# A change to a kernel

A Trainium2 kernel in raw Bass. Each change is traced through the code before it is run; then its result is given, and at the end why.

## The inputs

From the reference program:

~~~python
D_MODEL = 1024
BATCH = 1
SEQ = 1024
DEPTH = 1
SSM_GROUP = 16
SSM_GROUPS = 32
SSM_WIDTH = SSM_GROUP * SSM_GROUPS
SSM_STATE = 64
HEAD_DIM = 64
HEADS_PER_GROUP = 8
ATTN_PATTERNS = ((128, 1), (512, 4), (2048, 16))
N_ATTN_GROUPS = 3
ATTN_WIDTH = HEADS_PER_GROUP * HEAD_DIM
QKV_WIDTH = N_ATTN_GROUPS * ATTN_WIDTH
QBLK = 128
IN_WIDTH = SSM_WIDTH + 3 * QKV_WIDTH + 2 * D_MODEL
SPLIT_POINTS = (SSM_WIDTH, SSM_WIDTH + QKV_WIDTH, SSM_WIDTH + 2 * QKV_WIDTH,
                SSM_WIDTH + 3 * QKV_WIDTH, SSM_WIDTH + 3 * QKV_WIDTH + D_MODEL)
N_EXPERTS = 64
TOP_K = 8
N_EXPERT_GROUPS = 8
TOPK_GROUPS = 4
EXPERT_HIDDEN = 256
SHARED_HIDDEN = 256
ROUTED_SCALE = 2.5
DISPATCH_BLK = 128
LN_EPS = 1e-5
DEEPNORM_ALPHA = (2 * DEPTH) ** 0.25
DEEPNORM_BETA = (8 * DEPTH) ** -0.25
kernel_name = "s5_dilated_attn_gated_moe_deepnorm"
~~~

The reference program's inputs, by name, type and shape:

~~~text
x: float32 [1, 1024, 1024]
w_in: float32 [1, 1024, 7168]
b_in: float32 [1, 7168]
ssm_lam_re: float32 [1, 32, 64]
ssm_lam_im: float32 [1, 32, 64]
ssm_log_dt: float32 [1, 32]
ssm_b_re: float32 [1, 32, 64, 16]
ssm_b_im: float32 [1, 32, 64, 16]
ssm_c_re: float32 [1, 32, 16, 64]
ssm_c_im: float32 [1, 32, 16, 64]
ssm_d: float32 [1, 32, 16]
w_glu: float32 [1, 512, 512]
w_br_ssm: float32 [1, 512, 1024]
w_br_attn: float32 [1, 512, 1024]
w_out: float32 [1, 1024, 1024]
ln1_g: float32 [1, 1024]
ln1_b: float32 [1, 1024]
router_w: float32 [1, 1024, 64]
router_bias: float32 [1, 64]
exp_w_gate: float32 [1, 64, 1024, 256]
exp_w_up: float32 [1, 64, 1024, 256]
exp_w_down: float32 [1, 64, 256, 1024]
sh_w_gate: float32 [1, 1024, 256]
sh_w_up: float32 [1, 1024, 256]
sh_w_down: float32 [1, 256, 1024]
ln2_g: float32 [1, 1024]
ln2_b: float32 [1, 1024]
~~~

## The kernel

This version passes the check below. Parts that the changes do not touch are left out, as marked.

~~~python
from contextlib import ExitStack
import numpy as np
import concourse.bass as bass
from concourse import mybir
F32 = mybir.dt.float32
F32R = mybir.dt.float32r
BF16 = mybir.dt.bfloat16
FP16 = mybir.dt.float16
I32 = mybir.dt.int32
ALU = mybir.AluOpType
ACT = mybir.ActivationFunctionType
AX = mybir.AxisListType
P = 128
D = 1024
L = 1024
KD = D // P
NT = L // P
SSM_W, SSM_C, SSM_G, SSM_N = 512, 16, 32, 64
PAIRS = SSM_G // 2
T = 8
NCH = L // T
KP0 = (T - 1) * SSM_C
# ... lines 23 to 25 left out
IN_W = SSM_W + 3 * QKV + 2 * D
C_Q, C_K, C_V, C_GS, C_GA = SSM_W, SSM_W + QKV, SSM_W + 2 * QKV, SSM_W + 3 * QKV, SSM_W + 3 * QKV + D
NB_COL = IN_W // P
ROW = DH + 2
NE, EH = 64, 256
# ... lines 31 to 37 left out
class Chain:
    def __init__(self, eng, sem):
        self.eng, self.sem, self.base, self.n = eng, sem, 0, 0
# ... lines 41 to 43 left out
    def sync(self):
        self.eng.wait_ge(self.sem, self.base + self.n)
    def do(self, ins):
        self(ins)
        self.sync()
    def loop(self, i, per_turn):
        self.before, self.n, self.per_turn = self.base + self.n, 0, per_turn
        self.base = self.before + i * per_turn
    def end_loop(self, turns):
        assert self.n == self.per_turn, (self.n, self.per_turn)
        self.base, self.n = self.before + turns * self.per_turn, 0
# ... lines 55 to 66 left out
    def sb(self, name, shape, dt=F32):
        return self.stack.enter_context(self.nc.sbuf_tensor(name, shape, dt))
    def ps(self, name, shape, dt=F32):
        return self.stack.enter_context(self.nc.psum_tensor(name, shape, dt))
    def sem(self, name):
        self.sems.append(self.nc.alloc_semaphore(name))
        return self.sems[-1]
def constants(nc, m):
    c = {}
    c["ident"] = m.sb("ident", [P, P])
# ... lines 77 to 88 stand in the diff
        ch.sync()
        ch.do(pool.tensor_scalar(odd, odd, 0.5, 0.0, ALU.mult, ALU.add))
        ch.do(pool.tensor_scalar(near, odd, ROUND, -ROUND, ALU.add, ALU.add))
# ... lines 92 to 99 stand in the diff
                              pattern=[[-1, P]], channel_multiplier=1))
        ch.sync()
        ch(pool.affine_select(out=band, in_=band, compare_op=ALU.is_ge, fill=-NEG, base=P,
                              pattern=[[-1, 2 * P]], channel_multiplier=1))
        ch.sync()
        pool.sem_inc(c["ready"], 1)
    return c, write
def s5_parameters(pool, sem, t, out):
    ch = Chain(pool, sem)
    free = iter(range(24))
    new = lambda: t["scratch"][:, next(free), :]
    dt, er, ph, a, b, c2, n = (new() for _ in range(7))
    bits = t["bits"][:, :]
    def ts(o, i, s1, s2, op0, op1):
        ch.do(pool.tensor_scalar(o, i, s1, s2, op0, op1))
# ... lines 115 to 124 stand in the diff
        ts(n, b, ROUND, -ROUND, ALU.add, ALU.add)
        ts(b, n, -0.693359375, 0.0, ALU.mult, ALU.add)
        tt(a, a, b, ALU.add)
        ts(b, n, 2.12194440e-4, 0.0, ALU.mult, ALU.add)
        tt(a, a, b, ALU.add)
        poly(b, a, [1 / 5040, 1 / 720, 1 / 120, 1 / 24, 1 / 6, 0.5, 1.0, 1.0])
        ts(c2, n, 127.0, 8388608.0, ALU.add, ALU.mult)
# ... lines 132 to 138 left out
    ts(n, ph, 1.0 / (2 * float(np.pi)), 0.0, ALU.mult, ALU.add)
    ts(n, n, ROUND, -ROUND, ALU.add, ALU.add)
    for part in (6.28125, 1.9350051879882812e-3, 3.0199159819e-7):
        ts(b, n, -part, 0.0, ALU.mult, ALU.add)
        tt(ph, ph, b, ALU.add)
    ts(ph, ph, 0.5, 0.0, ALU.mult, ALU.add)
# ... lines 145 to 152 left out
    ts(sn, sn, 2.0, 0.0, ALU.mult, ALU.add)
    tt(cs, b, b, ALU.mult)
    ts(cs, cs, -2.0, 1.0, ALU.mult, ALU.add)
    tt(lbr, er, cs, ALU.mult)
    tt(lbi, er, sn, ALU.mult)
    ts(m1, lbr, -1.0, 0.0, ALU.add, ALU.add)
# ... lines 159 to 182 left out
        ch(pool.tensor_copy(out["rpow_re"][:, :, j], pr[:, :, T - 1 - j]))
        ch(pool.tensor_copy(out["rpow_im"][:, :, j], pi[:, :, T - 1 - j]))
    for j, (src, sign) in enumerate(((pr, 1.0), (pr, 1.0), (pi, 1.0), (pi, -1.0))):
        ch(pool.tensor_scalar(out["scan_fac"][:, j // 2, (j % 2) * PAIRS:(j % 2 + 1) * PAIRS],
                              src[:, :, T], sign, 0.0, ALU.mult, ALU.add))
    ch.sync()
# ... lines 189 to 196 stand in the diff
        w_lo = a.sb("u_w_lo", [P, WR, SSM_W], F32R)
        bias_u = a.sb("bias_u", [P, SSM_W])
        bias_rows = a.sb("bias_rows", [NB_COL, P])
        u_tok = keep["u_tok"]
        lam_rows = a.sb("lam_rows", [PAIRS, 3, P])
        dt_rows = a.sb("dt_rows", [PAIRS, 2])
        lam_raw = a.sb("lam_raw", [P, 3, PAIRS])
        b_raw = a.sb("b_raw", [P, 2, PAIRS, SSM_C])
        b_bar = a.sb("b_bar", [P, 2, PAIRS, SSM_C])
        c_rows = a.sb("c_rows", [P, 2, 2, P])
        c_col = a.sb("c_col", [P, 2, PAIRS, SSM_C])
        c_pow = a.sb("c_pow", [P, 2, PAIRS, T + 1, SSM_C])
        prod = [keep["ut_all"][:, :], keep["states"][:, :, :, :].rearrange("p r a k -> p (r a k)")]
        scratch = a.sb("lam_scratch", [P, 24, PAIRS])
        bits = a.sb("lam_bits", [P, PAIRS], I32)
        rden = a.sb("rden", [P, PAIRS])
        par = {n: a.sb("s5_" + n, [P, PAIRS, w]) for n, w in
               (("pow_re", T + 1), ("pow_im", T + 1), ("rpow_re", T), ("rpow_im", T))}
        par |= {n: a.sb("s5_" + n, [P, PAIRS]) for n in ("fac_re", "fac_im")}
        par["scan_fac"] = keep["scan_fac"]
# ... lines 217 to 219 left out
        b_pad = a.sb("b_pad", [P, 4, 2, SSM_C])
        ut_stage = a.sb("ut_stage", [P, 4, P])
        wt_stage = a.sb("wt_stage", [P, 2, 2, P])
        k_resp = a.sb("k_resp", [SSM_C, SSM_G, P])
        zeros = a.sb("k_zeros", [SSM_C, (T - 1) * SSM_C])
# ... lines 225 to 231 stand in the diff
        x_turned, x_hi_made, x_lo_made = a.sem("x_turned"), a.sem("x_hi_made"), a.sem("x_lo_made")
        p_turned, p_copied = a.sem("p_turned"), a.sem("p_copied")
        w_hi_made, w_lo_made, w_used = a.sem("uw_hi_made"), a.sem("uw_lo_made"), a.sem("uw_used")
        u_done, u_evac = a.sem("u_done"), a.sem("u_evac")
        den_ready, rden_ready, par_ready = a.sem("den_ready"), a.sem("rden_ready"), a.sem("par_ready")
# ... lines 237 to 241 left out
        ident = cst["ident"]
        x_d = io["x"][0].rearrange("(p s) d -> p s d", s=NT)
        w_d = io["w_in"][0].rearrange("(q k) n -> q k n", k=KD)
        b_row = io["b_in"]
        TURNS = SSM_G // 4
        ps_ut = ps_u[:, 0].rearrange("p a (b c) -> p (a b) c", b=2)
# ... lines 248 to 253 stand in the diff
            half, k = divmod(n - WR, KD)
            if k == KD - 1 and half >= 0:
                act.wait_ge(u_done, 4 * (half + 1))
            elif half >= 0:
                act.wait_ge(w_used, (KD - 1) * half + k + 1)
            act.activation(w_hi[:, n % WR, :], w_raw[:, n % RAW, :], ACT.Copy).then_inc(w_hi_made, 1)
        def s5_inputs(dve, ch):
            dve.wait_ge(par_ready, 1)
            dve.wait_ge(ld_par, 16 * (2 + 8 + 1))
            fr, fi = (par[n][:, :].unsqueeze(2).broadcast_to((P, PAIRS, SSM_C)) for n in ("fac_re", "fac_im"))
            pb = [prod[j][:, 0:PAIRS * SSM_C].rearrange("p (a c) -> p a c", c=SSM_C) for j in range(2)]
            for part, op in enumerate((ALU.subtract, ALU.add)):
                ch(dve.tensor_tensor(pb[0], b_raw[:, part, :, :], fr, ALU.mult))
                ch.do(dve.tensor_tensor(pb[1], b_raw[:, 1 - part, :, :], fi, ALU.mult))
                ch.do(dve.tensor_tensor(b_bar[:, part, :, :], pb[0], pb[1], op))
        def s5_outputs(dve, ch, step):
            W4 = (P, PAIRS, T + 1, SSM_C)
            pp = [prod[j][:, 0:PAIRS * (T + 1) * SSM_C].rearrange("p (a t c) -> p a t c", t=T + 1, c=SSM_C) for j in range(2)]
            cc = [c_col[:, j, :, :].unsqueeze(2).broadcast_to(W4) for j in range(2)]
            power = [par[n][:, :, :].unsqueeze(3).broadcast_to(W4) for n in ("pow_re", "pow_im")]
# ... lines 274 to 284 left out
        with nc.Block() as block:
            @block.sync
            def _(sp):
                def load_w(n):
                    if n >= RAW:
# ... lines 290 to 300 stand in the diff
                sp.dma_start(scr["c_pow"], c_pow[:, :, :, :, :].rearrange("p a b c d -> p (a b c d)")).then_inc(stored, 16)
                sp.wait_ge(zero_ready, 1)
                sp.dma_start(scr["k_pad"][:, :, 0:KP0], zeros[:, :].unsqueeze(1).broadcast_to((SSM_C, SSM_G, KP0))).then_inc(stored, 16)
                sp.wait_ge(kd_ready, 1)
                sp.dma_start(scr["k_pad"][:, :, KP0:KP0 + P], k_resp[:, :, :]).then_inc(stored, 16)
                sp.wait_ge(stored, 48)
            @block.gpsimd
            def _(pool):
                cst["write"](pool)
                pool.memset(zeros[:, :], 0.0).then_inc(zero_ready, 1)
                pool.memset(b_pad[:, :, :, :], 0.0).then_inc(zero_ready, 1)
                pool.wait_ge(lam_copied, 4)
                t = {"raw": lam_raw, "scratch": scratch, "bits": bits, "rden": rden,
                     "den": None, "den_ready": den_ready, "rden_ready": rden_ready}
                s5_parameters(pool, pool_ch, t, par)
                pool.sem_inc(par_ready, 1)
                with pool.Fori(0, TURNS) as it:
                    pool.wait_ge(copied_u, it + 1)
                    pool.tensor_copy(keep["ut_all"][:, bass.ds(it * 512, 512)],
# ... lines 320 to 336 stand in the diff
                            pe.wait_ge(x_hi_made, n - 3)
# ... lines 338 to 351 stand in the diff
                    for s in range(4 * half, 4 * half + 4):
                        if half and k == 0:
                            pe.wait_ge(u_evac, s - 3)
                        ins = mm3(pe, ps_u[:, s % 4, :, :].rearrange("p a b -> p (a b)"), xT_hi[:, k, s:L:NT], xT_lo[:, k, s:L:NT],
                                  w_hi[:, n % WR, :], w_lo[:, n % WR, :], k == 0, k == KD - 1)
# ... lines 357 to 362 left out
                with pe.Fori(0, TURNS) as it:
                    pe.wait_ge(staged, it + 1)
                    for g in range(4):
                        pe.transpose(ps_ut[:, g, :], u_stage[:, g, :], ident[:, :])
                    for j in range(4):
                        ins = pe.transpose(ps_wt[:, j // 2, j % 2, :], w_stage[:, j // 2, j % 2, :], ident[:, :])
                    ins.then_inc(turned, 1)
                    pe.wait_ge(k_copied, it)
                    for g in range(4):
                        for part in range(2):
                            rhs = c_pow[:, part, bass.ds(2 * it + g // 2, 1), 0:T, :]
                            ins = pe.matmul(ps_k[0:SSM_C, g, :], b_pad[:, g, part, :],
# ... lines 375 to 386 left out
                                                start=True, stop=True)
                    ins.then_inc(v_done, 1)
            @block.scalar
            def _(act):
                act.dma_start(dt_rows[:, :], io["ssm_log_dt"][0].rearrange("(a g) -> a g", g=2)).then_inc(ld_dt, 16)
# ... lines 392 to 419 stand in the diff
                act.wait_ge(p_turned, 2)
                for j in range(4):
                    act.activation(c_col[:, j // 2, 8 * (j % 2):8 * (j % 2) + 8, :],
                                   ps_x[:, 2, P * j:P * j + P].rearrange("p (a c) -> p a c", c=SSM_C), ACT.Copy).then_inc(p_copied, 1)
                for n in range(WR, 2 * KD):
                    split_hi(act, n)
                with act.Fori(0, TURNS) as it:
# ... lines 427 to 429 left out
                    act.activation(ut_stage[:, :, :], ps_ut, ACT.Copy).then_inc(copied_u, 1)
                    act.activation(wt_stage[:, :, :, :], ps_wt, ACT.Copy).then_inc(copied_w, 1)
                    act.wait_ge(k_done, it + 1)
                    act.activation(k_resp[:, bass.ds(4 * it, 4), :], ps_k[0:SSM_C, :, :], ACT.Copy).then_inc(k_copied, 1)
            @block.vector
            def _(dve):
                ch = Chain(dve, dve_ch)
                def split_lo(n):
                    dve.wait_ge(w_hi_made, n + 1)
                    dve.tensor_tensor(w_lo[:, n % WR, :], w_raw[:, n % RAW, :], w_hi[:, n % WR, :].bitcast(F32),
                                      ALU.subtract).then_inc(w_lo_made, 1)
                def evacuate(s):
                    dve.wait_ge(u_done, s + 1)
                    dve.tensor_tensor(u_tok[:, s, :], ps_u[:, s % 4, :, :].rearrange("p a b -> p (a b)"), bias_u[:, :],
                                      ALU.add).then_inc(u_evac, 1)
                for n in range(2 * NT):
                    dve.wait_ge(x_hi_made, n + 1)
                    s, h = n // 2, n % 2
                    dve.tensor_tensor(xT_lo[:, 4 * h:4 * h + 4, s:L:NT], ps_x[:, n % 4, :].rearrange("p (k t) -> p k t", k=4),
                                      xT_hi[:, 4 * h:4 * h + 4, s:L:NT].bitcast(F32), ALU.subtract).then_inc(x_lo_made, 1)
                    if n == 4:
                        for k in range(WR):
                            split_lo(k)
                for n in range(WR, 2 * KD):
                    if n == KD + 1:
                        dve.wait_ge(ld_bias, 16)
                        for s in range(2):
                            evacuate(s)
                    split_lo(n)
                    if n == KD - 3:
                        dve.wait_ge(den_ready, 1)
                        dve.reciprocal(rden[:, :], scratch[:, 11, :]).then_inc(rden_ready, 1)
                    if n == KD + 1:
                        for s in range(2, 4):
                            evacuate(s)
                    if n == KD + 3:
                        s5_inputs(dve, ch)
                    if n > KD + 3:
# ... lines 468 to 474 left out
                def stage(it, first=False):
                    if not first:
                        dve.wait_ge(turned, it)
                    for j in range(2):
                        for n, (w, part) in enumerate((("re", 0), ("im", 1), ("re", 1), ("im", 0))):
                            power = par["rpow_" + w][:, bass.ds(2 * it + j, 1), :].rearrange("p o s -> p (o s)")
                            ins = dve.tensor_tensor(w_prod[:, n, j, :].rearrange("p (s c) -> p s c", s=T),
                                                    power.unsqueeze(2).broadcast_to((P, T, SSM_C)),
                                                    b_bar[:, part, bass.ds(2 * it + j, 1), :].broadcast_to((P, T, SSM_C)), ALU.mult)
# ... lines 484 to 499 left out
                def keep_states(it):
                    dve.wait_ge(v_done, it + 1)
                    dve.tensor_copy(keep["states"][:, :, bass.ds(2 * it, 2), 1:NCH + 1],
# ... lines 503 to 511 left out
                eye = ident[0:SSM_C, 0:SSM_C].unsqueeze(1).broadcast_to((SSM_C, SSM_G, SSM_C))
                ch.do(dve.tensor_tensor(d_row[:, :, :], d_row[:, :, :], eye, ALU.mult))
                dve.tensor_tensor(k_resp[:, :, 0:SSM_C], k_resp[:, :, 0:SSM_C], d_row[:, :, :],
                                  ALU.add).then_inc(kd_ready, 1)
def attention(nc, m, cst, io, xT_hi, xT_lo, keep, scr):
    with ExitStack() as stack:
        a = Memory(nc, stack)
        RAW, WR = 3, 2
        NBLK, NU, TURNS = 8, 16, NG * HP
        GU = NU * HP
        w_raw = a.sb("v_w_raw", [P, RAW, 512])
        w_hi = a.sb("v_w_hi", [P, WR, 512], F32R)
        w_lo = a.sb("v_w_lo", [P, WR, 512], F32R)
        bias_v = a.sb("bias_v", [P, 512])
        v_cur = keep["u_tok"]
# ... lines 527 to 536 left out
        scan_prod = a.sb("scan_prod", [P, 2, 2 * PAIRS])
# ... lines 538 to 540 left out
        ld_vw, ld_bv, v_done = [a.sem(f"ld_vw{j}") for j in range(RAW)], a.sem("ld_bv"), a.sem("v_done")
# ... lines 542 to 552 left out
        ident = cst["ident"]
# ... lines 554 to 569 left out
        def block_cols(g, blk, before=False):
# ... lines 571 to 588 left out
        def sp_load_v(sp, n):
            g, k = n // (2 * KD), n % KD
            if n >= RAW:
                sp.wait_ge(vw_lo_made, n - RAW + 1)
            sp.dma_start(w_raw[:, n % RAW, :], w_d[:, k, C_V + 512 * g:C_V + 512 * g + 512]).then_inc(ld_vw[n % RAW], 16)
        def sp_load_bias(sp, g):
            if g:
                sp.wait_ge(v_evac, NBLK * g)
            sp.dma_start(bias_v[:, :], b_d[:, C_V + 512 * g:C_V + 512 * g + 512].broadcast_to((P, 512))).then_inc(ld_bv, 16)
        def act_split_v(act, n):
            act.wait_ge(ld_vw[n % RAW], 16 * (n // RAW + 1))
            half, k = divmod(n - WR, KD)
# ... lines 601 to 604 left out
            act.activation(w_hi[:, n % WR, :], w_raw[:, n % RAW, :], ACT.Copy).then_inc(vw_hi_made, 1)
        def dve_split_v(dve, n):
            dve.wait_ge(vw_hi_made, n + 1)
            dve.tensor_tensor(w_lo[:, n % WR, :], w_raw[:, n % RAW, :], w_hi[:, n % WR, :].bitcast(F32),
# ... lines 609 to 616 left out
        def pe_v_step(pe, g, half, k, banks):
            n = 2 * KD * g + KD * half + k
            pe.wait_ge(vw_lo_made, n + 1)
            for bank in banks:
# ... lines 621 to 629 left out
                ins = mm3(pe, ps_st[:, bank, :], lhs[0], lhs[1], w_hi[:, n % WR, :], w_lo[:, n % WR, :], k == 0, k == KD - 1)
# ... lines 631 to 674 left out
        def act_split(act, n):
# ... lines 676 to 684 left out
            act.activation(qk_hi[which][:, :, :], raw_of(n), ACT.Copy, scale=1.0 if which else -LO).then_inc(qk_hi_made, 1)
# ... lines 686 to 708 left out
        def bias_of(which, h, rows):
            c = (C_Q, C_K)[which] // P + h
            return keep["bias_T"][rows, c:c + 1]
# ... lines 712 to 845 left out
        def act_turned(act, w):
# ... lines 847 to 850 left out
            act.activation(probs_T[:, 0, 0:n], ps_st[:, 2, 0:n], ACT.Copy).then_inc(tc_even, 1)
# ... lines 852 to 960 left out
def branch_outputs(nc, m, cst, io, keep, scr, ya_hi, ya_lo, y_tok):
    with ExitStack() as stack:
# ... lines 963 to 979 left out
        ident = cst["ident"]
# ... lines 981 to 983 left out
        with nc.Block() as block:
            @block.sync
            def _(sp):
                def operators(half):
# ... lines 988 to 992 left out
                    for t in range(T):
                        sp.dma_start(k_op[SSM_C * t:SSM_C * t + SSM_C, groups, :],
                                     scr["k_pad"][:, groups, KP0 - SSM_C * t:KP0 - SSM_C * t + P]).then_inc(ld_k[half], 16)
# ... lines 996 to 1003 left out
            def _(pe):
                def merged(s):
# ... lines 1006 to 1032 left out
            def _(act):
                for s in range(NT + 2):
# ... lines 1035 to 1047 left out
                    if s >= 2:
                        n = s - 2
                        act.wait_ge(ya_turned, n + 1)
                        act.activation(ya_hi[:, :, n:L:NT], ps_a[:, n % 2, :].rearrange("p (c t) -> p c t", c=4), ACT.Copy).then_inc(ya_hi_made, 1)
            @block.vector
            def _(dve):
                ch = Chain(dve, dve_sem)
                def weigh(s):
# ... lines 1056 to 1070 left out
                    dve.tensor_tensor(wts[:, b, 3, :, :], wts[:, b, 1, :, :],
                                      den[:, b, 1, :].unsqueeze(1).broadcast_to((P, NG, NH)), ALU.mult).then_inc(wts_ready, 1)
# ... lines 1073 to 1102 left out
def gated_ssm(nc, m, cst, io, y_tok, y_T, y_hi, y_lo):
    with ExitStack() as stack:
# ... lines 1105 to 1114 left out
        ident = cst["ident"]
# ... lines 1116 to 1118 left out
        with nc.Block() as block:
# ... lines 1120 to 1141 left out
            def _(act):
                def tiles(first):
                    for s in range(first, first + 4):
                        act.wait_ge(turned, s + 1)
                        act.activation(tile(y_hi, s), bank(s), ACT.Copy).then_inc(y_hi_made, 1)
                tiles(0)
                act.wait_ge(ld, 16)
                act.activation(w_hi[:, :, :], w_raw[:, :, :], ACT.Copy).then_inc(w_hi_made, 1)
                tiles(4)
                for n in range(12):
# ... lines 1152 to 1154 left out
                    if n >= 4:
# ... lines 1156 to 1158 left out
                        act.activation(part(y_hi, n - 4), part(y_T, n - 4), ACT.Copy).then_inc(y2_hi_made, 1)
# ... lines 1160 to 1176 left out
def merge(nc, m, cst, io, xT_hi, xT_lo, y2, ya, keep, merged):
    with ExitStack() as stack:
# ... lines 1179 to 1200 left out
        half = lambda h: slice(512 * h, 512 * h + 512)
        def split_hi(act, w, n):
            act.wait_ge(ld[w], 16 * n)
            act.activation(hi[w][:, :, :], raw[w][:, :, :], ACT.Copy).then_inc(hi_made[w], 1)
# ... lines 1205 to 1254 left out
        with nc.Block() as block:
# ... lines 1256 to 1280 left out
            def _(pool):
                with pool.Fori(0, KD) as j:
                    pool.wait_ge(sig_made[0], 2 * j)
                    pool.wait_ge(sig_made[1], 2 * j)
                    pool.tensor_copy(bias[:, 0:1], keep["bias_T"][:, bass.ds(C_GS // P + j, 1)])
                    pool.tensor_copy(bias[:, 1:2], keep["bias_T"][:, bass.ds(C_GA // P + j, 1)]).then_inc(bias_ready, 1)
class LayerNorm:
    def __init__(self, a, name, rows):
# ... lines 1289 to 1291 left out
        self.loaded, self.var, self.root, self.scale, self.normal, self.scaled, self.ready = (
            a.sem(f"{name}_{n}") for n in ("loaded", "var", "root", "scale", "normal", "scaled", "ready"))
    def load(self, sp, gain, shift):
        for src, t in ((gain, self.gain), (shift, self.shift)):
            sp.dma_start(t[:, :], src.broadcast_to((P, D))).then_inc(self.loaded, 16)
# ... lines 1297 to 1316 left out
    def plus_shift(self, pool, s):
        pool.wait_ge(self.scaled, s + 1)
        pool.tensor_tensor(self.rows(s), self.rows(s), self.shift[:, :], ALU.add).then_inc(self.ready, 1)
def output_projection(nc, m, cst, io, merged, scr):
    with ExitStack() as stack:
# ... lines 1322 to 1328 left out
        ld_w, ld_x = [a.sem("ld_wo0"), a.sem("ld_wo1")], a.sem("ld_wox")
        mh, ml, wh, wl = a.sem("m_hi_made"), a.sem("m_lo_made"), a.sem("wo_hi_made"), a.sem("wo_lo_made")
        done, read, stored, dve_sem = (a.sem("wo_" + n) for n in ("done", "read", "stored", "dve_ch"))
        x_d = io["x"][0].rearrange("(p s) d -> p s d", s=NT)
        x1_d = scr["x1"][0:L, 0:D].rearrange("(p s) d -> p s d", s=NT)
        w_d = io["w_out"][0].rearrange("(j p) n -> p j n", p=P)
        with nc.Block() as block:
            @block.sync
            def _(sp):
# ... lines 1338 to 1343 left out
                sp.dma_start(x_in[:, :, :], x_d).then_inc(ld_x, 16)
                for s in range(NT):
                    sp.wait_ge(norm.ready, s + 1)
# ... lines 1347 to 1366 left out
            def _(act):
                for j in range(KD):
                    act.activation(m_hi[:, j, :], merged[:, j, :], ACT.Copy).then_inc(mh, 1)
                    act.wait_ge(ld_w[j % 2], 16 * (j // 2 + 1))
                    act.activation(w_hi[:, j, :], w_raw[:, j % 2, :], ACT.Copy).then_inc(wh, 1)
# ... lines 1372 to 1377 left out
            def _(dve):
                ch = Chain(dve, dve_sem)
                for j in range(KD):
                    dve.wait_ge(mh, j + 1)
                    dve.tensor_tensor(m_lo[:, j, :], merged[:, j, :], m_hi[:, j, :].bitcast(F32), ALU.subtract).then_inc(ml, 1)
                    dve.wait_ge(wh, j + 1)
                    dve.tensor_tensor(w_lo[:, j, :], w_raw[:, j % 2, :], w_hi[:, j, :].bitcast(F32), ALU.subtract).then_inc(wl, 1)
                dve.wait_ge(ld_x, 16)
# ... lines 1386 to 1407 left out
def route_and_share(nc, m, cst, io, scr, tab):
    with ExitStack() as stack:
# ... lines 1410 to 1458 left out
        ld_x = (ld_x0, ld_x1, a.sem("rs_ld_x2"), a.sem("rs_ld_x3"))
# ... lines 1460 to 1464 left out
        ident = cst["ident"]
        d_raw = raw[0][:, :, :].rearrange("p k n -> p (k n)").rearrange("p (c n) -> p c n", c=2)
        with nc.Block() as block:
            @block.sync
            def _(sp):
                for s in range(NT):
                    if s >= NB:
                        sp.wait_ge(turned, 2 * (s - NB + 1))
                    sp.dma_start(x_in[:, s % NB, :], x1_d[:, s, :]).then_inc(ld_x[s % NB], 16)
                    if s == 1:
                        sp.dma_start(r_raw[:, :, :], io["router_w"][0].rearrange("(q k) n -> q k n", k=KD)).then_inc(ld_r, 16)
                        sp.dma_start(bias[:, :], io["router_bias"].broadcast_to((P, NE))).then_inc(ld_b, 16)
# ... lines 1477 to 1479 left out
                for lo_row, n in ((L, P), (L + P, REST)):
                    sp.dma_start(scr["x1"][lo_row:lo_row + n, :], zero[0:n, :]).then_inc(zeros_out, 16)
                    sp.dma_start(scr["acc"][lo_row:lo_row + n, :], zero[0:n, 0:D]).then_inc(zeros_out, 16)
                sp.wait_ge(w_lo_made, 2)
                sp.dma_start(d_raw, io["sh_w_down"][0].rearrange("(c p) n -> p c n", p=P)).then_inc(ld_dn, 16)
                for s in range(NT):
# ... lines 1486 to 1489 left out
                    sp.dma_start(x_in[:, s % 2, :], x1_d[:, s, :]).then_inc(ld_x[s % 2], 16)
                    if s == 0:
                        sp.wait_ge(gates_ready, 1)
                        sp.dma_start(scr["x1"][0:L, D:D + NE].rearrange("(p s) e -> p s e", s=NT), gates[:, :, :]).then_inc(gates_out, 16)
# ... lines 1494 to 1503 left out
            def _(pool):
# ... lines 1505 to 1518 left out
                ch.do(pool.affine_select(out=low8[:, :, :], in_=low8[:, :, :], compare_op=ALU.is_gt, fill=0.0, base=0,
                                         pattern=[[1, 8], [-1, 8]], channel_multiplier=0))
                ch.do(pool.affine_select(out=tri[:, :], in_=tri[:, :], compare_op=ALU.is_gt, fill=0.0, base=0,
                                         pattern=[[1, P]], channel_multiplier=-1))
                ch.do(pool.affine_select(out=trif[:, :], in_=trif[:, :], compare_op=ALU.is_gt, fill=0.0, base=0,
                                         pattern=[[1, NE]], channel_multiplier=-1))
                pool.sem_inc(pat_ready, 1)
            @block.tensor
            def _(pe):
                for s in range(NT):
                    pe.wait_ge(ld_x[s % NB], 16 * (s // NB + 1))
# ... lines 1530 to 1597 left out
            def _(act):
                act.wait_ge(ld_r, 16)
                act.activation(r_hi[:, :, :], r_raw[:, :, :], ACT.Copy).then_inc(w_hi_made, 1)
                for n in range(2 * NT):
                    act.wait_ge(turned, n + 1)
                    s, half = n // 2, n % 2
                    act.activation(xT_hi[:, 4 * half:4 * half + 4, s:L:NT], ps_t[:, n % 2, :].rearrange("p (k t) -> p k t", k=4),
                                   ACT.Copy).then_inc(x_hi_made, 1)
                act.wait_ge(ld_w, 32)
                for w in range(2):
                    act.activation(hi[w][:, :, :], raw[w][:, :, :], ACT.Copy).then_inc(w_hi_made, 1)
                for half in range(2):
                    act.wait_ge(logits_done, half + 1)
                    act.activation(logits_T[:, 512 * half:512 * half + 512], ps_s[0:NE, 2 + half, :], ACT.Copy).then_inc(logits_copied, 1)
                act.wait_ge(r_done, 1)
                act.activation(score[:, :, :], ps_r[:, :, :], ACT.Sigmoid).then_inc(score_ready, 1)
                for n in range(4):
# ... lines 1615 to 1619 left out
                    act.activation(h_hi[:, n // 2, 512 * (n % 2):512 * (n % 2) + 512], h[:, :], ACT.Copy).then_inc(h_hi_made, 1)
                act.wait_ge(ld_dn, 16)
                act.activation(d_hi[:, :, :], d_raw, ACT.Copy).then_inc(w_hi_made, 1)
            @block.vector
            def _(dve):
                ch = Chain(dve, dve_sem)
                tt, ts = dve.tensor_tensor, dve.tensor_scalar
# ... lines 1627 to 1682 left out
                tt(gates[:, :, :], gates[:, :, :], tot[:, 1, :].unsqueeze(2).broadcast_to(W), ALU.mult).then_inc(gates_ready, 1)
# ... lines 1684 to 1713 left out
                for s in range(NT):
                    dve.wait_ge(dn_done, s + 1)
                    dve.wait_ge(ld_x[s % 2], 16 * (NT // NB + s // 2 + 1))
# ... lines 1717 to 1721 left out
def experts(nc, m, cst, io, scr, tab):
    with ExitStack() as stack:
# ... lines 1724 to 1762 left out
        ident = cst["ident"]
# ... lines 1764 to 1769 left out
        with nc.Block() as block:
# ... lines 1771 to 1790 left out
            def _(pool):
# ... lines 1792 to 1808 left out
                def keep_gate(n, j, uses):
                    e = pool.value_load(tab["item_e"][0:1, bass.ds(n, 1)], min_val=0, max_val=NE - 1)
                    hold(gathered[j], 32 * uses)
                    pool.tensor_copy(g_main[j][:, :], x_main[j][:, bass.ds(e + D, 1)]).then_inc(gate_kept, 1)
                    pool.tensor_copy(g_rest[j][:, :], x_rest[j][:, bass.ds(e + D, 1)]).then_inc(gate_kept, 1)
# ... lines 1814 to 1840 left out
            def _(pe):
# ... lines 1842 to 1850 left out
                def turn_rows(j, uses):
                    pe.wait_ge(gathered[j], 32 * uses)
                    for b in range(2):
                        for k in range(4):
                            ins = pe.transpose(ps_t[:, b, P * k:P * k + P], x_main[j][:, 4 * b + k:D:KD], ident[:, :])
                        ins.then_inc(turned, 1)
                    for k in range(KD):
                        ins = pe.transpose(ps_t[:, 2, REST * k:REST * k + REST], x_rest[j][:, k:D:KD], ident[0:REST, 0:REST])
# ... lines 1859 to 1901 left out
            def _(act):
                def split_hi(w, j, uses, piece):
# ... lines 1904 to 1906 left out
                    act.activation(hi[j][w][:, cols], raw[j][w][:, cols], ACT.Copy).then_inc(hi_made, 1)
                def rows_hi(n):
                    for b in range(3):
# ... lines 1910 to 1914 left out
                        act.activation(out, in_, ACT.Copy).then_inc(xhi_made, 1)
                def turn(n, j, ahead1, ahead2, pair):
                    uses = pair + 1 + j
                    def low_products(g):
                        act.wait_ge(gu_done, 4 * n + g + 1)
                        act.activation(cross[:, g % 2, :], ps_gu[:, g % 2, CAP:2 * CAP], ACT.Copy).then_inc(cross_made, 1)
# ... lines 1921 to 1940 left out
                    for seg in range(4):
# ... lines 1942 to 1946 left out
                        act.activation(y[j][:, cols], ps_y[0:rows, seg % 3, :], ACT.Copy, scale=g[j][:, 0:1]).then_inc(y_evac, 1)
# ... lines 1948 to 1959 left out
            def _(dve):
# ... lines 1961 to 1975 left out
                def select(n):
                    e = dve.value_load(tab["item_e"][0:1, bass.ds(n, 1)], min_val=0, max_val=NE - 1)
                    chi.do(tt(here[:, :], slots[:, :], tab["item_base"][:, bass.ds(n, 1)].broadcast_to((P, CAP)), ALU.add))
                    tt(sel[:, :, :], tab["pos_m"][:, :, bass.ds(e, 1)].broadcast_to((P, NT, CAP)),
                       here[:, :].unsqueeze(1).broadcast_to((P, NT, CAP)), ALU.is_equal).then_inc(sel_ready, 1)
                def indices(n, j):
                    dve.wait_ge(sums_done, n + 1)
                    for c, (rows, out) in enumerate(((P, idx_main[j]), (REST, idx_rest[j]))):
# ... lines 1984 to 2037 left out
def output_norm(nc, m, io, scr, out):
    with ExitStack() as stack:
        a = Memory(nc, stack)
        rows = a.sb("ln2_rows", [P, NT, D])
# ... lines 2042 to 2046 left out
        with nc.Block() as block:
            @block.sync
            def _(sp):
# ... lines 2050 to 2053 left out
                for s in range(NT):
                    sp.wait_ge(norm.ready, s + 1)
# ... lines 2056 to 2082 left out
def hybrid_layer(nc, io, scr, out):
    with ExitStack() as stack:
        m = Memory(nc, stack)
        cst, cst["write"] = constants(nc, m)
        with ExitStack() as mixer:
            a = Memory(nc, mixer)
            merged = a.sb("merged", [P, KD, L])
            keep = {"bias_T": a.sb("bias_T", [P, NB_COL]), "ut_all": merged[:, 0:4, :].rearrange("p a b -> p (a b)")}
# ... lines 2091 to 2096 stand in the diff
                keep["states"] = b.sb("states", [P, 2, PAIRS, NCH + 1])
                keep["scan_fac"] = b.sb("scan_fac", [P, 2, 2 * PAIRS])
                mixer_input(nc, b, cst, io, xT_hi, xT_lo, keep, scr)
                attention(nc, b, cst, io, xT_hi, xT_lo, keep, scr)
                ya = [b.sb("ya_" + n, [P, 4, L], F32R) for n in ("hi", "lo")]
                branch_outputs(nc, b, cst, io, keep, scr, ya[0], ya[1], y_tok)
                y2 = [b.sb("y2_" + n, [P, 4, L], F32R) for n in ("hi", "lo")]
                gated_ssm(nc, b, cst, io, y_tok, y_T, y2[0], y2[1])
                merge(nc, b, cst, io, xT_hi, xT_lo, y2, ya, keep, merged)
            output_projection(nc, a, cst, io, merged, scr)
        tab = {"pos_m": m.sb("pos_m", [P, NT, NE]), "item_e": m.sb("item_e", [1, P], I32),
               "item_base": m.sb("item_base", [P, P]), "loops": m.sb("loops", [1, 1], I32)}
        route_and_share(nc, m, cst, io, scr, tab)
        experts(nc, m, cst, io, scr, tab)
        output_norm(nc, m, io, scr, out)
def kernel(**inputs):
# ... lines 2113 to 2115 left out
    arrays, io = {}, {}
    for name, value in inputs.items():
        arr = np.ascontiguousarray(value)
        arrays["in_" + name] = arr
        io[name] = nc.dram_tensor("in_" + name, arr.shape, mybir.dt.from_np(arr.dtype), kind="ExternalInput").ap()
    out = nc.dram_tensor("out_0", (1, L, D), F32, kind="ExternalOutput").ap()
    scr = {"c_pow": nc.dram_tensor("scr_c_pow", (P, 2 * PAIRS * (T + 1) * SSM_C), F32).ap(),
           "k_pad": nc.dram_tensor("scr_k_pad", (SSM_C, SSM_G, KP0 + P), F32).ap(),
           "att": nc.dram_tensor("scr_att", (NG, L, NH * ROW), F32).ap(),
           "x1": nc.dram_tensor("scr_x1", (L + CAP, D + NE), F32).ap(),
           "acc": nc.dram_tensor("scr_acc", (L + CAP, D), F32).ap()}
# ... lines 2127 to 2129 left out
~~~

## The check

Each version is built for the chip and then run in the instruction-level simulator with its race detector on. The run must end, and the outputs must be finite and agree with the reference within bounds. A version can fail by a data race, a semaphore race, a deadlock, NaN or inf, wrong values, a read of memory that it has not written, or a refusal by the build. The simulator fills memory that was never written with NaN and refuses most reads of bytes that still belong to an earlier tile.

## Change 1, to the kernel above

~~~diff
--- before.py
+++ after.py
@@ -77,12 +77,14 @@
     c["mask_band"] = m.sb("mask_band", [P, 2 * P], BF16)
     c["mask_pair"] = m.sb("mask_pair", [P, P], BF16)
     parity = m.sb("parity", [P, 2, P])
-    c["ready"] = m.sem("const_ready")
+    c["ready"], c["ident_ready"] = m.sem("const_ready"), m.sem("const_ident_ready")
     chain_sem = m.sem("const_chain")
     def write(pool):
         ch = Chain(pool, chain_sem)
         ident, band, pair = (c[n][:, :] for n in ("ident", "mask_band", "mask_pair"))
-        ch(pool.memset(ident, 0.0))
+        ch.do(pool.memset(ident, 0.0))
+        pool.affine_select(out=ident, in_=ident, compare_op=ALU.not_equal, fill=1.0, base=0,
+                           pattern=[[-1, P]], channel_multiplier=1).then_inc(c["ident_ready"], 1)
         ch(pool.memset(band, 0.0))
         odd, near = parity[:, 0, :], parity[:, 1, :]
         ch(pool.iota(odd, pattern=[[-1, P]], base=0, channel_multiplier=1, allow_small_or_imprecise_dtypes=True))
@@ -92,8 +94,6 @@
         ch.do(pool.tensor_tensor(odd, odd, near, ALU.subtract))
         ch.do(pool.tensor_tensor(odd, odd, odd, ALU.mult))
         ch.do(pool.tensor_scalar(pair, odd, -4.0 * NEG, 0.0, ALU.mult, ALU.add))
-        ch(pool.affine_select(out=ident, in_=ident, compare_op=ALU.not_equal, fill=1.0, base=0,
-                              pattern=[[-1, P]], channel_multiplier=1))
         ch(pool.affine_select(out=band, in_=band, compare_op=ALU.is_ge, fill=-NEG, base=0,
                               pattern=[[1, 2 * P]], channel_multiplier=-1))
         ch(pool.affine_select(out=pair, in_=pair, compare_op=ALU.is_ge, fill=-NEG, base=0,
@@ -115,10 +115,10 @@
     def tt(o, i, j, op):
         ch.do(pool.tensor_tensor(o, i, j, op))
     def poly(o, x, coefs):
-        ts(o, x, coefs[0], coefs[1], ALU.mult, ALU.add)
-        for c in coefs[2:]:
-            tt(o, o, x, ALU.mult)
-            ts(o, o, c, 0.0, ALU.add, ALU.add)
+        ts(o, x, coefs[0], 0.0, ALU.mult, ALU.add)
+        for c in coefs[1:-1]:
+            ch.do(pool.scalar_tensor_tensor(out=o, in0=o, scalar=c, in1=x, op0=ALU.add, op1=ALU.mult))
+        ts(o, o, coefs[-1], 0.0, ALU.add, ALU.add)
     def exp(o, x):
         ts(a, x, -87.0, 88.0, ALU.max, ALU.min)
         ts(b, a, 1.0 / float(np.log(2.0)), 0.0, ALU.mult, ALU.add)
@@ -189,8 +189,7 @@
 def mixer_input(nc, m, cst, io, xT_hi, xT_lo, keep, scr):
     with ExitStack() as stack:
         a = Memory(nc, stack)
-        XR = 2
-        x_tok = a.sb("x_tok", [P, XR, D])
+        x_tok = keep["x_tok"]
         RAW, WR = 4, 2
         w_raw = a.sb("u_w_raw", [P, RAW, SSM_W])
         w_hi = a.sb("u_w_hi", [P, WR, SSM_W], F32R)
@@ -225,7 +224,7 @@
         d_row = a.sb("d_row", [SSM_C, SSM_G, SSM_C])
         ps_x = a.ps("ps_x", [P, 4, 512])
         ps_u = a.ps("ps_u", [P, NT // 2, 2, 256])
-        ld_x = [a.sem(f"ld_x{j}") for j in range(XR)]
+        ld_x = [a.sem(f"ld_x{j}") for j in range(NT)]
         ld_dt, dt_ready, ld_lam, lam_copied = (a.sem(n) for n in ("ld_dt", "dt_ready", "ld_lam", "lam_copied"))
         ld_w = [a.sem(f"ld_uw{j}") for j in range(RAW)]
         ld_par, ld_bias = a.sem("ld_par"), a.sem("ld_bias")
@@ -248,6 +247,7 @@
         ps_wt = ps_u[:, 1].rearrange("p a (b c) -> p a b c", b=2)
         ps_k = ps_u[:, 2].rearrange("p a (b c) -> p (a b) c", b=2)
         ps_v = ps_u[:, 3].rearrange("p a (b c) -> p a b c", b=2)
+        ps_bias, ps_lam = ps_u[:, 2, 0, :], ps_u[:, 3, 0, :]
         N_PAR = 4
         def split_hi(act, n):
             act.wait_ge(ld_w[n % RAW], 16 * (n // RAW + 1))
@@ -290,11 +290,21 @@
                         sp.wait_ge(w_lo_made, n - RAW + 1)
                     sp.dma_start(w_raw[:, n % RAW, :], w_d[:, n % KD, 0:SSM_W]).then_inc(ld_w[n % RAW], 16)
                 for s in range(NT):
-                    if s >= XR:
-                        sp.wait_ge(x_turned, 2 * (s - XR + 1))
-                    sp.dma_start(x_tok[:, s % XR, :], x_d[:, s, :]).then_inc(ld_x[s % XR], 16)
-                    if s < RAW:
-                        load_w(s)
+                    sp.dma_start(x_tok[:, s, :], x_d[:, s, :]).then_inc(ld_x[s], 16)
+                    if 2 <= s < 2 + WR:
+                        load_w(s - 2)
+                for n in range(WR, RAW):
+                    load_w(n)
+                for j, n in enumerate(("ssm_b_re", "ssm_b_im")):
+                    sp.dma_start(b_raw[:, j, :, :], io[n][0].rearrange("(a g) n c -> (g n) a c", g=2)).then_inc(ld_par, 16)
+                for j, n in enumerate(("ssm_c_re", "ssm_c_im")):
+                    for half in range(2):
+                        for g in range(2):
+                            sp.dma_start(c_rows[:, j, half, SSM_N * g:SSM_N * g + SSM_N],
+                                         io[n][0, 16 * half + g:16 * half + 16:2].rearrange("a c n -> a c n")).then_inc(ld_par, 16)
+                sp.dma_start(d_row[:, :, :], io["ssm_d"].rearrange("o g c -> o (g c)").broadcast_to((SSM_C, SSM_G * SSM_C))
+                             .rearrange("p (g c) -> p g c", c=SSM_C)).then_inc(ld_par, 16)
+                sp.dma_start(bias_u[:, :], b_row[:, 0:SSM_W].broadcast_to((P, SSM_W))).then_inc(ld_bias, 16)
                 for n in range(RAW, 2 * KD):
                     load_w(n)
                 sp.wait_ge(cpow_ready, 1)
@@ -320,17 +330,9 @@
                                      ut_stage[:, :, :].rearrange("p a b -> p (a b)")).then_inc(ut_kept, 1)
             @block.tensor
             def _(pe):
-                pe.wait_ge(cst["ready"], 1)
-                pe.wait_ge(ld_lam, 16 * 3)
-                pe.wait_ge(dt_ready, 1)
-                pe.transpose(ps_x[:, 2, 0:NB_COL], bias_rows[:, :], ident[0:NB_COL, 0:NB_COL])
-                for j in range(3):
-                    ins = pe.transpose(ps_x[:, 3, 32 * j:32 * j + PAIRS], lam_rows[:, j, :], ident[0:PAIRS, 0:PAIRS])
-                ins.then_inc(p_turned, 1)
+                pe.wait_ge(cst["ident_ready"], 1)
                 for s in range(NT):
-                    pe.wait_ge(ld_x[s % XR], 16 * (s // XR + 1))
-                    if s == 1:
-                        pe.wait_ge(lam_copied, 4)
+                    pe.wait_ge(ld_x[s], 16)
                     for h in range(2):
                         n = 2 * s + h
                         if n >= 4:
@@ -338,14 +340,22 @@
                             pe.wait_ge(x_lo_made, n - 3)
                         for j in range(4):
                             ins = pe.transpose(ps_x[:, n % 4, P * j:P * j + P],
-                                               x_tok[:, s % XR, 4 * h + j:D:KD], ident[:, :])
+                                               x_tok[:, s, 4 * h + j:D:KD], ident[:, :])
                         ins.then_inc(x_turned, 1)
+                    if s == 0:
+                        pe.wait_ge(ld_lam, 16 * 3)
+                        pe.wait_ge(dt_ready, 1)
+                        pe.transpose(ps_bias[:, 0:NB_COL], bias_rows[:, :], ident[0:NB_COL, 0:NB_COL])
+                        for j in range(3):
+                            ins = pe.transpose(ps_lam[:, 32 * j:32 * j + PAIRS], lam_rows[:, j, :], ident[0:PAIRS, 0:PAIRS])
+                        ins.then_inc(p_turned, 1)
                 pe.wait_ge(x_hi_made, 2 * NT)
                 pe.wait_ge(x_lo_made, 2 * NT)
                 pe.wait_ge(ld_par, 16 * (2 + 8 + 1))
                 for j in range(4):
                     ins = pe.transpose(ps_x[:, 2, P * j:P * j + P], c_rows[:, j // 2, j % 2, :], ident[:, :])
                 ins.then_inc(p_turned, 1)
+                pe.wait_ge(lam_copied, 4)
                 for n in range(2 * KD):
                     half, k = divmod(n, KD)
                     pe.wait_ge(w_lo_made, n + 1)
@@ -392,28 +402,19 @@
                 act.dma_start(bias_rows[:, :], b_row[0].rearrange("(c p) -> c p", p=P)).then_inc(ld_lam, 16)
                 act.dma_start(lam_rows[:, 0, :], io["ssm_lam_re"][0].rearrange("(a g) n -> a (g n)", g=2)).then_inc(ld_lam, 16)
                 act.dma_start(lam_rows[:, 1, :], io["ssm_lam_im"][0].rearrange("(a g) n -> a (g n)", g=2)).then_inc(ld_lam, 16)
-                for j, n in enumerate(("ssm_b_re", "ssm_b_im")):
-                    act.dma_start(b_raw[:, j, :, :], io[n][0].rearrange("(a g) n c -> (g n) a c", g=2)).then_inc(ld_par, 16)
-                for j, n in enumerate(("ssm_c_re", "ssm_c_im")):
-                    for half in range(2):
-                        for g in range(2):
-                            act.dma_start(c_rows[:, j, half, SSM_N * g:SSM_N * g + SSM_N],
-                                          io[n][0, 16 * half + g:16 * half + 16:2].rearrange("a c n -> a c n")).then_inc(ld_par, 16)
-                act.dma_start(d_row[:, :, :], io["ssm_d"].rearrange("o g c -> o (g c)").broadcast_to((SSM_C, SSM_G * SSM_C))
-                              .rearrange("p (g c) -> p g c", c=SSM_C)).then_inc(ld_par, 16)
-                act.dma_start(bias_u[:, :], b_row[:, 0:SSM_W].broadcast_to((P, SSM_W))).then_inc(ld_bias, 16)
                 act.wait_ge(ld_dt, 16)
                 act.activation(lam_rows[:, 2, :].rearrange("a (g n) -> a g n", g=2),
                                dt_rows[:, :].unsqueeze(2).broadcast_to((PAIRS, 2, SSM_N)), ACT.Copy).then_inc(dt_ready, 1)
-                act.wait_ge(p_turned, 1)
-                act.activation(keep["bias_T"][:, :], ps_x[:, 2, 0:NB_COL], ACT.Copy).then_inc(lam_copied, 1)
-                for j in range(3):
-                    act.activation(lam_raw[:, j, :], ps_x[:, 3, 32 * j:32 * j + PAIRS], ACT.Copy).then_inc(lam_copied, 1)
                 for n in range(2 * NT):
                     act.wait_ge(x_turned, n + 1)
                     s, h = n // 2, n % 2
                     act.activation(xT_hi[:, 4 * h:4 * h + 4, s:L:NT],
                                    ps_x[:, n % 4, :].rearrange("p (k t) -> p k t", k=4), ACT.Copy).then_inc(x_hi_made, 1)
+                    if n == 1:
+                        act.wait_ge(p_turned, 1)
+                        for j in range(3):
+                            act.activation(lam_raw[:, j, :], ps_lam[:, 32 * j:32 * j + PAIRS], ACT.Copy).then_inc(lam_copied, 1)
+                        act.activation(keep["bias_T"][:, :], ps_bias[:, 0:NB_COL], ACT.Copy).then_inc(lam_copied, 1)
                     if n == 3:
                         for k in range(WR):
                             split_hi(act, k)
@@ -2091,6 +2092,7 @@
             y_T = merged[:, 0:4, :]
             y_tok = merged[:, 4:8, :].rearrange("p a (b c) -> p (a b) c", b=2)
             keep["u_tok"] = y_tok
+            keep["x_tok"] = merged[:, :, :]
             with ExitStack() as branches:
                 b = Memory(nc, branches)
                 xT_hi, xT_lo = b.sb("xT_hi", [P, KD, L], F32R), b.sb("xT_lo", [P, KD, L], F32R)
~~~

### Trace

1. Hunks in order.
- Constants: new semaphore `ident_ready`; `ident` memset becomes `ch.do`, its `affine_select` moves up and increments `ident_ready` instead of the chain.
- `poly`: add-and-multiply steps become `scalar_tensor_tensor` on the Pool engine.
- `x_tok`: the two-slot buffer becomes `keep["x_tok"]`, eight slots in `merged`.
- `ld_x`: eight semaphores.
- `ps_bias`, `ps_lam`: views of `ps_u` banks 2 and 3.
- SP: x loads without waits, weight loads moved, parameter loads taken from ACT.
- PE: waits `ident_ready`; bias/lambda transposes follow tile 0; `lam_copied` wait moves before the u matmuls.
- ACT: parameter DMAs leave; the four copies move to n == 1.
- `hybrid_layer`: `keep["x_tok"] = merged[:, :, :]`.

2. Ident. `ch.do(pool.memset(ident, 0.0))` waits for its chain completion, so the select reads zeros even across Q7 cores. The select is outside the chain. Does any reader rely on `ready`? In this block PE starts with `pe.wait_ge(cst["ident_ready"], 1)`, attached to the select itself. The DVE read is `eye = ident[0:SSM_C, 0:SSM_C]`, long after `x_hi_made`, which depends on `x_turned`, which PE raises after `ident_ready`. Both are ordered.

3. The removed `pe.wait_ge(cst["ready"], 1)` also covered the masks. No printed line of this block reads them. Pool itself executes `ch.sync()` over every mask write before leaving its stream, and the next phase is in a later `nc.Block()`. Any further wait inside attention is in left-out lines. The order of the mask writes among themselves is unchanged: band, iota and pair keep their syncs.

4. Poly for `[c0..c7]`. Before: c0·x+c1, then ·x, +c2, and so on. Now: c0·x; then for c1..c6, (o+c)·x; then +c7. With three coefficients: c0x, (c0x+c1)x, plus c2. The same polynomial. Each step goes through `ch.do`, so each read of `o` waits for its write. In `poly(b, a, ...)` output and x differ; an aliased call would already destroy x in the old first step. Is the new instruction legal on Pool? Operands are [128,16] fp32 SBUF with an immediate scalar, no PSUM. The Trainium skill does not say whether Pool takes this op; it lists the compiler's quadrant check for `scalar_tensor_tensor`, and all operands here start at partition 0. This remains the residual legality risk.

5. Storage of x. `merged` is [128, 8, 1024]; `x_tok[:, s, :]` takes 1024 columns, s = 0..7, exactly in range. The transposes read `4*h+j:D:KD`: 128 columns each. Space falls by the 8 KiB of the old buffer. But slots 4..7 are `u_tok`, and slots 0..3 are `ut_all`, also `prod[0]`. Can a write there precede a transpose's read?
 - `evacuate(0)` writes the first 512 columns of slot 4 after `u_done >= 1`. PE issues the u matmuls only after `pe.wait_ge(x_hi_made, 2 * NT)`, i.e. 16; ACT raises the sixteenth after `x_turned >= 16`, carried by the last transpose. All reads of x are complete.
 - `s5_inputs` writes `prod[0]` at n == 11, after DVE itself waited `x_hi_made >= 16`. Ordered.
 - Pool writes `ut_all` after `copied_u`, whose ACT copy follows staging and later PE transposes. Ordered.
 The DMA writes are ordered too: PE waited `ld_x[s] >= 16` on each of eight separate semaphores, one DMA each.

6. Does anything printed need the old contents of `merged`? This phase is its first use, and `s5_inputs` writes `pb[0]` and `pb[1]` before reading them. `keep["x_tok"]` is set before the printed `mixer_input` call.

7. SP queue. All x DMAs issue without waits. s=2 calls `load_w(0)`, s=3 `load_w(1)`; afterwards n=2,3, all below RAW=4, without waits. Parameters: 2 + 8 + 1 = 11 DMAs on `ld_par`, and waits ask for `16 * (2 + 8 + 1)`, the full sum, so no partial count is relied upon. `ld_bias` gets 16. Then `load_w(4)` waits `w_lo_made >= 1`, and the last, n=15, waits 12. Those come from DVE's splits, fed by loads already issued. No wait stands before the parameter loads, so PE's `ld_par` wait is fed.

8. PE/ACT trips. ACT first waits `ld_dt`, writes lambda row 2 and raises `dt_ready`. PE s=0 sends n=0,1, then waits `ld_lam >= 48` (three DMAs, all on ACT before any wait) and `dt_ready >= 1`, transposes, and raises `p_turned` to 1. ACT takes n=0,1, waits for that 1, copies four times, reaches `lam_copied = 4`. PE s=1 goes to ps_x banks 2,3 without reuse waits; n=4 waits `x_hi_made` and `x_lo_made >= 1`, both from n=0. n=15 waits 12. ACT at n==3 splits two weights that SP loaded without waits. No cycle.

9. `p_turned`: could the second increment satisfy the first wait? PE reaches it after `x_hi_made >= 16`, which ACT reaches only past `act.wait_ge(p_turned, 1)`. No ambiguity. Pool's `lam_copied >= 4` includes all three lambda copies, regardless of their new order.

10. PSUM. `ps_bias[:, 0:NB_COL]`: 7168/128 = 56 of 256 columns. `ps_lam`: up to 80. They lie in ps_u banks 2 and 3, while x transposes use the four ps_x banks. ACT reads them while PE works elsewhere. The first u matmul into ps_u comes after `pe.wait_ge(lam_copied, 4)`, so ACT's reads are finished; `k == 0` starts a new group there, so bits left by the transposes do not matter. The c transposes into ps_x bank 2 still follow both 16-counts. DVE touches these ps_u banks only after `u_done`.

11. Semaphores: six more in the mixer and one long-lived. The total, with left-out lines, cannot be formed; 256 exist and the printed mixer list is far below that.

12. Weighing: no ordering or value fault appears. The riskiest access is x in `merged` beneath `u_tok` and `prod[0]`; it is closed by `pe.wait_ge(x_hi_made, 2 * NT)` for `evacuate` and DVE's own sixteenth `x_hi_made` wait for `prod[0]`. The remaining doubt is the Pool form of `scalar_tensor_tensor`. The version is expected to pass.

Verdict before the run: it passes the check (chance of passing: 86 in 100).

### Result

The version was refused by the build.

~~~text
ValueError: I-158: Engine Pool is invalid for TensorScalarPtr instruction. Must be DVE. A scalar_tensor_tensor runs only on the Vector engine (DVE), and the compiler refuses the program. Use nc.vector.scalar_tensor_tensor
  line 325, in _: s5_parameters(pool, pool_ch, t, par)
  line 135, in s5_parameters: exp(dt, ldt)
  line 130, in exp: poly(b, a, [1 / 5040, 1 / 720, 1 / 120, 1 / 24, 1 / 6, 0.5, 1.0, 1.0])
  line 120, in poly: ch.do(pool.scalar_tensor_tensor(out=o, in0=o, scalar=c, in1=x, op0=ALU.add, op1=ALU.mult))
~~~

## Trying a fix

I-158 says that a scalar_tensor_tensor runs only on the Vector engine, and that Pool was given one. The frames lead from `s5_parameters` through `exp(dt, ldt)` to `poly(b, a, ...)`, where change 1 put `pool.scalar_tensor_tensor` in the loop over `coefs[1:-1]`. The first of its six turns is already refused, so no wait or value is involved. Step 4 left this legality open and step 12 expected a pass. A repair can form (o + c)·x from instructions that Pool takes. `ts` and `tt` are such instructions. Moving the step to DVE would need a handshake per coefficient. Without the fused step, the two lines shaped around it cost an instruction more than multiply-and-add, so `poly` returns to `coefs[0], coefs[1]` and pairs. No other printed line has this operation.

~~~diff
--- before.py
+++ after.py
@@ -116,8 +116,8 @@
         ch.do(pool.tensor_tensor(o, i, j, op))
     def poly(o, x, coefs):
-        ts(o, x, coefs[0], 0.0, ALU.mult, ALU.add)
-        for c in coefs[1:-1]:
-            ch.do(pool.scalar_tensor_tensor(out=o, in0=o, scalar=c, in1=x, op0=ALU.add, op1=ALU.mult))
-        ts(o, o, coefs[-1], 0.0, ALU.add, ALU.add)
+        ts(o, x, coefs[0], coefs[1], ALU.mult, ALU.add)
+        for c in coefs[2:]:
+            tt(o, o, x, ALU.mult)
+            ts(o, o, c, 0.0, ALU.add, ALU.add)
     def exp(o, x):
         ts(a, x, -87.0, 88.0, ALU.max, ALU.min)
~~~

The refused instruction is gone, and `poly` issues the same waited Pool instructions as the passing kernel, so its values and chain counts are known to work. No space or semaphore is added. The remaining risk is a fault hidden behind the build refusal: x stored in `merged`, the early `ident_ready`, or the transposes in `ps_u`. The waits on `x_hi_made`, `p_turned` and `lam_copied` order these in the printed lines, so a pass is likely. Chance of passing: 90 in 100.

The patched version passed the check.

The run confirms that `poly` builds again and that the rest of change 1 passes with it; it was not run on a chip. The patch cures the fault for the check and gives up the fused step. The first try says that moving the step to DVE "would need a handshake per coefficient"; the loop held nothing else, so one handover around its six turns would do. The moved waits were not tested singly.

## Why change 1 failed

The engine alone decides: the refusal states that this instruction kind exists only on the Vector engine, so shapes, dtypes and waits play no part. Before the change, `poly` was safe because it used only `ts` and `tt`, kinds that Pool runs throughout `s5_parameters`. With eight coefficients the fused form takes 8 instructions and the restored one 13.

On a chip. The build refuses this version, so no program exists and nothing reaches a chip.

The trace in hindsight. Step 4 went wrong. It reached the deciding line, asked "Is the new instruction legal on Pool?", and answered with partition count, dtype, an immediate scalar and no PSUM operand. Those are operand facts and do not settle whether the engine has the instruction. The step left the doubt as a residue. Step 12 repeated it and expected a pass, which the verdict put at 86 in 100.

The printed code gave a warning before the run. In the kernel before the change every printed Pool arithmetic call is `tensor_scalar` with immediates, `tensor_tensor` or `tensor_copy`, beside `memset`, `iota` and `affine_select`. `scalar_tensor_tensor` on Pool was new with this change. That absence proves nothing alone, but it made this the one operation with no support.

The deciding counts of steps 7, 10 and 11 hold on a recount: `load_w(15)` waits for 12, the parameter loads number 11, `NB_COL` is 56 and seven semaphores are added, six in the mixer and one long-lived. The check reported no race or deadlock in the patched version, which keeps the reordered `ident`, the storage of x in `merged` and the moved loads.

To carry over. When a change fuses two Pool operations into an instruction the kernel never issued on that engine, check that the engine accepts that instruction kind, apart from whether its operands are legal. `scalar_tensor_tensor` is accepted only on the Vector engine.
